# A change to a kernel

A Trainium2 kernel in raw Bass. Each change is traced through the code before it is run; then its result is given, and at the end why.

## The inputs

From the reference program:

~~~python
D_MODEL = 1024
BATCH = 1
SEQ = 256
DEPTH = 2
GRID_W = 64
CTX_LEN = 256
ROPE_BASE = 10000.0
NORM_EPS = 1e-6
LB_FLOOR = 1e-30
Q_BLOCK = 128
CHUNK = 64
GLA_HEADS = 4
GLA_DK = 32
GLA_DV = 64
GLA_GATE_RANK = 16
GLA_GATE_NORM = 16.0
HG_HEADS = 4
HG_DIM = 64
MLA_HEADS = 4
MLA_Q_RANK = 192
MLA_KV_RANK = 128
MLA_NOPE = 64
MLA_ROPE = 32
MLA_DV = 64
DIFF_HEADS = 4
DIFF_DQK = 32
DIFF_DV = 64
PEER_HEADS = 8
PEER_NKEYS = 128
PEER_N_EXPERTS = PEER_NKEYS * PEER_NKEYS
PEER_DQ = 256
PEER_TOPK = 16
TOKEN_BLOCK = 128
GLA_COLS = (GLA_HEADS * GLA_DK, GLA_HEADS * GLA_DK, GLA_HEADS * GLA_DV, GLA_HEADS * GLA_DV, GLA_GATE_RANK, GLA_GATE_RANK)
HG_COLS = (HG_HEADS * HG_DIM,) * 5
MLA_COLS = (MLA_Q_RANK, MLA_KV_RANK, MLA_ROPE)
DIFF_COLS = (DIFF_HEADS * 2 * DIFF_DQK, DIFF_HEADS * 2 * DIFF_DQK, DIFF_HEADS * DIFF_DV)
MIXER_COLS = (sum(GLA_COLS), sum(HG_COLS), sum(MLA_COLS), sum(DIFF_COLS))
IN_COLS = sum(MIXER_COLS)
~~~

The reference program's inputs, by name, type and shape:

~~~text
x: float32 [1, 256, 1024]
c: float32 [1, 1024]
ctx: float32 [1, 256, 1024]
c_ctx: float32 [1024]
ada_w: float32 [2, 1024, 6144]
ada_b: float32 [2, 6144]
norm_mix_g: float32 [2, 1024]
norm_ffn_g: float32 [2, 1024]
w_in: float32 [2, 1024, 3200]
w_out: float32 [2, 1024, 1024]
gla_gate_w: float32 [2, 2, 16, 128]
gla_gate_b: float32 [2, 2, 128]
gla_norm_g: float32 [2, 64]
hgrn_lb_raw: float32 [2, 256]
hgrn_norm_g: float32 [2, 64]
mla_q_norm_g: float32 [2, 192]
mla_kv_norm_g: float32 [2, 128]
mla_w_uq: float32 [2, 192, 384]
mla_w_ukv: float32 [2, 128, 512]
diff_lambda: float32 [2, 4, 32]
diff_norm_g: float32 [2, 64]
peer_wq: float32 [2, 1024, 2048]
peer_keys: float32 [2, 8, 2, 128, 128]
peer_u: float32 [2, 16384, 1024]
peer_v: float32 [2, 16384, 1024]
final_norm_g: float32 [1024]
~~~

## The kernel

This version passes the check below. Parts that the changes do not touch are left out, as marked.

~~~python
from contextlib import ExitStack
import itertools
import math
import numpy as np
import concourse.bass as bass
from concourse import mybir
F32 = mybir.dt.float32
F32R = mybir.dt.float32r
U32 = mybir.dt.uint32
BF16 = mybir.dt.bfloat16
I32 = mybir.dt.int32
ALU = mybir.AluOpType
ACT = mybir.ActivationFunctionType
AX = mybir.AxisListType.X
P = 128
BANK = 512
EPS = 1e-6
D_MODEL = 1024
DC = D_MODEL // P
CTX = 256
SEQ = 256
T = CTX + SEQ
TT = T // P
DEPTH = 2
GRID_W = 64
ROPE_BASE = 10000.0
GLA_DK = 32
# ... lines 28 to 33 left out
MLA_DQ = MLA_NOPE + MLA_ROPE
DIFF_DQK = 32
GATE0 = 0
HQ = 4
GQ, GK = 6, 7
HZ = 8
CQ0, CQ1, CKV = 12, 13, 14
DQ, DK = 15, 17
FM = 19
# ... lines 43 to 53 left out
PH = 8
NKEY = 128
TOPK = 16
GROWS = 8
TB = 64
STAT = 7
# ... lines 60 to 62 left out
class Chain:
    def __init__(self, sem):
        self.sem, self.n = sem, 0
# ... lines 66 to 71 left out
def f32(ap):
    return ap.bitcast(F32)
# ... lines 74 to 77 left out
def bc(ap, axis, n):
    ap = ap.unsqueeze(axis)
    shape = list(ap.shape)
    shape[axis] = n
    return ap.to_broadcast(shape)
# ... lines 83 to 87 left out
def build(nc, d, out):
    ctx = ExitStack()
    layer_sems = []
    def sem(name):
        layer_sems.append(nc.alloc_semaphore(name=name))
        return layer_sems[-1]
    def clear_layer_sems():
# ... lines 95 to 102 stand in the diff
        mods = [sb(ctx, f"mod{l}", [P, 6 * DC, 2]) for l in range(DEPTH)]
        ident = sb(ctx, "ident", [P, P])
        ones = sb(ctx, "ones", [P, P])
        meanD = sb(ctx, "meanD", [P, P])
# ... lines 107 to 118 left out
        epscol = sb(ctx, "epscol", [P, 1])
        dve_chain = Chain(ctx.enter_context(nc.semaphore("dve_chain")))
        ada_slab_in = [ctx.enter_context(nc.semaphore(f"ada_slab_in{r}")) for r in range(2)]
        ada_bias_in, ada_zeroed, ada_row_mm, ada_row_ev, ada_col_mm, ada_added = (
            ctx.enter_context(nc.semaphore(f"ada_{x}")) for x in ("bias_in", "zeroed", "row_mm", "row_ev", "col_mm", "added"))
        ada_before = [0, 0, 0]
        class AdaPart:
            def __init__(self, st, l, first, n, banks, slabs=None, row=None):
# ... lines 127 to 132 left out
                if slabs is None:
                    ada_before[2] += n
                    own = sb(st, f"{tag}_slab", [P, 2, DC, BANK])
# ... lines 136 to 142 left out
            def load(self, sp, i):
                c = self.first + i
                if i == 0:
                    sp.dma_start(self.bias[:], d["ada_b"][self.l, :, 4 * c:4 * (c + self.n)]).then_inc(ada_bias_in, 16)
                if i >= self.ring:
                    sp.wait_ge(ada_row_mm, self.chunks0 + i - self.ring + 1)
                src = d["ada_w"][self.l, :, c * BANK:(c + 1) * BANK].rearrange("(k p) n -> p k n", p=P)
                sp.dma_start(self.slabs[i % self.ring], src).then_inc(self.slab_in[i % self.ring], 16)
            def clear(self, dve):
                for r in range(1 if self.single else 2):
                    zeroed = nc.vector.memset(ps[:, self.banks[r], :], 0.0)
                zeroed.then_inc(ada_zeroed, 1)
# ... lines 155 to 187 left out
        def phase_start(l, first, n, slabs, row, sq, weights, gain, w_in, g_in):
# ... lines 189 to 194 left out
            with ExitStack() as st:
                ada = AdaPart(st, l, first, n, (0, 1, 2), slabs, row)
                with nc.Block() as block:
# ... lines 198 to 222 left out
                    def _(act):
                        act.wait_ge(c_in, 16)
                        nc.scalar.activation(silu_c[:], cvec[:], ACT.Silu).then_inc(c_done, 1)
                        act.wait_ge(x_in, 16)
                        for k in range(DC):
                            nc.scalar.activation(sq[k], xT[:, k, :], ACT.Square).then_inc(sq_done, 1)
                        for i in range(n):
                            ada.evac(act, i)
                    @block.vector
                    def _(dve):
                        ada.clear(dve)
                        nc.vector.memset(ones[:], 1.0)
                        nc.vector.memset(meanD[:], 1.0 / D_MODEL).then_inc(mean_set, 1)
                        nc.vector.memset(onecol[:], 1.0)
                        nc.vector.memset(epscol[:], EPS)
                        ada.add_bias(dve)
        class QueryWeights:
            RW = 4
            def __init__(self, st, l):
# ... lines 242 to 251 stand in the diff
                for c in range(self.RW):
                    self.load(sp, c)
                sp.dma_start(self.kT[:], d["keysT"][self.l]).then_inc(self.k_in, 16)
            def high(self, act, c):
                act.wait_ge(self.w_in[c % self.RW], 16 * (c // self.RW + 1))
                nc.scalar.activation(self.wh[:, c % 2], self.slab[:, c % self.RW], ACT.Copy).then_inc(self.hi_done, 1)
            def low(self, pool, c):
# ... lines 259 to 357 stand in the diff
            NT = 2 * TT
            order = [HZ, HZ + 1, HZ + 2, HZ + 3, CQ1] + [c for c in range(FM) if c not in (HZ, HZ + 1, HZ + 2, HZ + 3, CQ1)]
            w_in = [sem(f"proj_w_in{l}_{r}") for r in range(RW)]
            t_in = [sem(f"projt_w_in{l}_{r}") for r in range(2)]
            hi_done, lo_done, mm_done, ev_done, thi_done, tlo_done, tmm_done, tend = (
                sem(f"proj_{x}{l}") for x in ("hi", "lo", "mm", "ev", "thi", "tlo", "tmm", "tend"))
            loaded, z_done, z_read, e_ready, e_done, f_ready, l_done = (
                sem(f"gates_{x}{l}") for x in ("loaded", "z_done", "z_read", "e_ready", "e_done", "f_ready", "l_done"))
            g_in, sq_done, sum_done, root_done, scaled, full_hi, full_lo0, full_lo1, shifted = (
                sem(f"norm_mix{l}_{x}") for x in ("g_in", "sq", "sum", "root", "scaled", "hi", "lo0", "lo1", "shifted"))
            own = [lo if c in (0, 1, 2, 3, HQ, HQ + 1, GQ, CQ0, DQ, DQ + 1) else 0 for c in range(FM)]
# ... lines 369 to 371 left out
            with ExitStack() as st:
                slab = sb(st, f"proj_slab{l}", [P, RW, DC, P])
                wh = sb(st, f"proj_wh{l}", [P, WB, DC, P], F32R)
                wl = sb(st, f"proj_wl{l}", [P, WB, DC, P], F32R)
# ... lines 376 to 380 left out
                gain = sb(st, f"norm_mix{l}_g", [P, DC])
                amp = sb(st, f"norm_mix{l}_amp", [P, DC, 2])
                rstd = tslab[:, 0, 0:T]
# ... lines 384 to 469 left out
                        def high(p):
                            act.wait_ge(w_in[p % RW], 16 * (p // RW + 1))
                            if p >= WB:
                                act.wait_ge(mm_done, p - WB + 1)
                            nc.scalar.activation(wh[:, p % WB], slab[:, p % RW], ACT.Copy).then_inc(hi_done, 1)
# ... lines 475 to 514 left out
                    def _(pool):
                        for j, k in enumerate(POOL_K):
                            pool.wait_ge(full_hi, k + 1)
                            for v, x, y, w in segments:
                                last = nc.gpsimd.tensor_scalar(mix[:, k, x:y], mix[:, k, x:y], mods[l][:, k, w:w + 1], None, ALU.add)
                            last.then_inc(shifted, 1)
                            pool.wait_ge(shifted, j + 1)
                            nc.gpsimd.tensor_tensor(hp[1][:, k, :], mix[:, k, :], f32(hp[0][:, k, :]), ALU.subtract).then_inc(full_lo0, 1)
# ... lines 523 to 592 left out
                        def low(p):
                            dve.wait_ge(hi_done, p + 1)
                            nc.vector.tensor_tensor(wl[:, p % WB], slab[:, p % RW], f32(wh[:, p % WB]), ALU.subtract).then_inc(lo_done, 1)
# ... lines 596 to 637 left out
        def phase_scan(l, lo, fm, tm, hk, cum, mix):
# ... lines 639 to 650 left out
            with ExitStack() as st:
# ... lines 652 to 687 left out
                with nc.Block() as block:
# ... lines 689 to 701 left out
                    def _(dve):
# ... lines 703 to 732 left out
                        def gather(pr):
                            for u, unit in enumerate(UNITS):
                                for m in range(2):
# ... lines 736 to 748 left out
                                    for j, (dr, i) in enumerate(unit):
                                        L = LEVELS[i]
# ... lines 751 to 919 left out
        def phase_attn(l, lo, fm, tm, mix, ada_part):
# ... lines 921 to 930 left out
            ND = HEADS * nt
# ... lines 932 to 1101 left out
                        def turn(n):
                            pe.wait_ge(diag_done, c0[n + 1])
                            if n >= 2:
                                pe.wait_ge(ptc_done, n - 1)
                            for s in range(keys_of[n] // P):
                                for c in range(ncomp[n]):
                                    mm = nc.tensor.matmul(ps[:, 4 + n % 2, s * P:(s + 1) * P], pr[:, n % 2, c, s * P:(s + 1) * P],
                                                          dg[:, n % 2, c, :], start=(c == 0), stop=(c == ncomp[n] - 1))
                            mm.then_inc(t_done, 1)
# ... lines 1111 to 1223 left out
        def add_gated(l, k, which, src, lo, hi=T):
            n = []
            for v, (a, b) in enumerate(((lo, min(CTX, hi)), (max(lo, CTX), hi))):
                if a < b:
                    w = 1 - v
                    n.append(nc.vector.scalar_tensor_tensor(out=xT[:, k, a:b], in0=src[:, a - lo:b - lo],
# ... lines 1230 to 1236 stand in the diff
            POOL_X = (4, 5, 2)
            RW = 4
            n = T - lo
            (loaded, sq_done, sum_done, root_done, inv_done, spread_mm, spread_used, mixed) = (
                sem(f"post_{x}{l}") for x in ("loaded", "sq", "sum", "root", "inv", "spread_mm", "spread_used", "mixed"))
            w_in = [sem(f"out_w_in{l}_{r}") for r in range(RW)]
# ... lines 1243 to 1254 stand in the diff
                xl = sb(st, f"out_xl{l}", [P, DC, n], F32R)
                sqn = sb(st, f"out_sq{l}", [P, 2, n])
                with nc.Block() as block:
                    @block.sync
                    def _(sp):
                        sp.dma_start(heads[:], d["heads"]).then_inc(loaded, 16)
                        sp.dma_start(back[:], d["heads_back"]).then_inc(loaded, 16)
                        sp.dma_start(g[:], d["g_head"][l]).then_inc(loaded, 16)
                        for c in range(DC):
# ... lines 1264 to 1269 stand in the diff
                            act.wait_ge(w_in[c % RW], 16 * (c // RW + 1))
                            if c >= 2:
                                act.wait_ge(mm_done, c - 1)
                            nc.scalar.activation(wh[:, c % 2], slab[:, c % RW], ACT.Copy).then_inc(hi_done, 1)
# ... lines 1274 to 1283 left out
                        nc.scalar.activation(rs[:, lo:], ps[0:12, 4, lo:], ACT.Sqrt, bias=epscol[0:12]).then_inc(root_done, 1)
                        high(0)
                        high(1)
                        for j, k in enumerate(chunks):
                            act.wait_ge(mixed, j + 1)
                            nc.scalar.activation(xh[:, k, :], mix[:, k, lo:], ACT.Copy).then_inc(xhi_done, 1)
                        for c in range(DC):
                            if c >= 2:
# ... lines 1292 to 1297 stand in the diff
                    def _(pool):
                        def low(c):
                            pool.wait_ge(hi_done, c + 1)
                            nc.gpsimd.tensor_tensor(wl[:, c % 2], slab[:, c % RW], f32(wh[:, c % 2]), ALU.subtract).then_inc(lo_done, 1)
                        def residue(k):
                            pool.wait_ge(xhi_done, ready.index(k) + 1)
                            nc.gpsimd.tensor_tensor(xl[:, k, :], mix[:, k, lo:], f32(xh[:, k, :]), ALU.subtract).then_inc(xlo_pool, 1)
                        residue(POOL_X[0])
                        residue(POOL_X[1])
                        low(0)
                        low(1)
# ... lines 1309 to 1314 stand in the diff
                            pe.wait_ge(next_sq, c + 1)
                            nc.tensor.matmul(ps[:, STAT, 0:n], meanD[:], sqn[:, c % 2, :], start=(c == 0), stop=(c == DC - 1)).then_inc(next_mm, 1)
                        pe.wait_ge(loaded, 48)
                        for j in range(6):
                            pe.wait_ge(sq_done, j + 1)
                            mm = nc.tensor.matmul(ps[0:12, 4, lo:], heads[:, j, :], sq[:, j, lo:], start=(j == 0), stop=(j == 5))
                        mm.then_inc(sum_done, 1)
# ... lines 1322 to 1344 left out
                    def _(dve):
# ... lines 1346 to 1354 left out
                        for j, c in enumerate(chunks):
                            dve.wait_ge(spread_mm, j + 1)
                            gain = nc.vector.scalar_tensor_tensor(out=mix[:, c, lo:], in0=mix[:, c, lo:], scalar=g[:, j // 2:j // 2 + 1],
                                                                  in1=ps[:, 5 + j % 2, lo:], op0=ALU.mult, op1=ALU.mult)
                            if c < 4:
                                gain.then_inc(spread_used, 1)
                                dve.wait_ge(spread_used, j + 1)
                                gain = nc.vector.tensor_tensor(mix[:, c, lo:], mix[:, c, lo:], fm[:, GATE0 + c, lo:], ALU.mult)
                            gain.then_inc(mixed, 1)
                            if j and chunks[j - 1] not in POOL_X:
                                residue(chunks[j - 1])
                        residue(chunks[5])
# ... lines 1367 to 1373 stand in the diff
            HP = 2 * PH
            w_in, k_in, hi_done, lo_done = q.w_in, q.k_in, q.hi_done, q.lo_done
# ... lines 1376 to 1378 left out
            neg_set, ranked, dist_done, spread_out, chosen = (sem(f"route_{x}{l}") for x in ("neg_set", "ranked", "dist", "spread_out", "chosen"))
            LONG, SHORT = 4, 4
            NLONG = LONG * TOPK
            NCAND = NLONG + (TOPK - LONG) * SHORT
            NG = 2
            HG = PH // NG
            HK = HG * TOPK
            HP_G = HP // NG
            with ExitStack() as st:
                slab, wh, wl, kT = q.slab, q.wh, q.wl, q.kT
                qT = sb(st, f"route_q{l}", [P, 2, n])
                s_sb = sb(st, f"route_s{l}", [P, 2, nt, NKEY])
                s2 = sb(st, f"route_s2{l}", [P, nt, NKEY])
                top = sb(st, f"route_top{l}", [P, nt, HP, TOPK])
                idx = sb(st, f"route_idx{l}", [P, NG, 2, nt, HG, TOPK], U32)
                cand = sb(st, f"route_cand{l}", [P, nt, NCAND])
# ... lines 1395 to 1403 stand in the diff
                by_slot = (spare[:], kT[:].rearrange("p c k -> p (c k)").bitcast(BF16).rearrange("p (a k) -> p a k", a=TOPK))
                bmax = sb(st, f"route_bmax{l}", [P, nt, PH])
                esum = sb(st, f"route_esum{l}", [P, nt, PH])
                negs = sb(st, f"route_negs{l}", [P, TOPK])
                ada = AdaPart(st, *ada_part, (5, 6, 7)) if ada_part else None
# ... lines 1409 to 1412 left out
                with nc.Block() as block:
                    @block.sync
                    def _(sp):
                        for c in range(HP):
                            if c >= RW:
                                sp.wait_ge(lo_done, c - RW + 1)
                                q.load(sp, c)
                            if c >= ADA0 + 2:
                                ada.load(sp, c - ADA0 - 2)
                        for i in range(with_q - 2, ada.n):
                            ada.load(sp, i)
                    @block.tensor
                    def _(pe):
                        def sub_scores(c):
# ... lines 1427 to 1430 left out
                            for t in range(nt):
                                mm = nc.tensor.matmul(ps[:, 2 + c % 2, t * P:(t + 1) * P], qT[:, c % 2, t * P:(t + 1) * P], kT[:, c, :],
                                                      start=True, stop=True)
                            mm.then_inc(s_mm, 1)
                        for c in range(HP):
                            pe.wait_ge(lo_done, c + 1)
# ... lines 1437 to 1442 stand in the diff
                            if c < 2:
                                sub_scores(c)
# ... lines 1445 to 1463 left out
                    def _(act):
# ... lines 1465 to 1475 left out
                        def distances(g, o, n):
                            act.wait_ge(ranked, g + 1)
                            for x in range(o, o + n):
                                j, a = x // TOPK, x % TOPK
                                last = nc.scalar.activation(dist[g][:, j, a], ranks[:, 1 + 2 * j],
                                                            ACT.Identity, bias=negs[:, a:a + 1])
                                if a == TOPK - 1:
                                    last.then_inc(dist_done, 1)
                        def by_slots(g, j):
# ... lines 1485 to 1490 stand in the diff
                            if 2 <= c < HP - 2:
                                w_hi(c + 2)
                            if c >= 2:
                                act.wait_ge(s_mm, c - 1)
                            nc.scalar.activation(qT[:, c % 2, :], ps[:, c % 2, 0:n], ACT.Copy).then_inc(q_ev, 1)
# ... lines 1496 to 1521 left out
                    def _(pool):
                        for c in range(2, HP):
                            pool.wait_ge(hi_done, c + 1)
                            nc.gpsimd.tensor_tensor(wl[:, c % 2], slab[:, c % RW], f32(wh[:, c % 2]), ALU.subtract).then_inc(lo_done, 1)
                    @block.vector
                    def _(dve):
# ... lines 1528 to 1563 left out
                        def pick(g, j):
# ... lines 1565 to 1570 left out
                            w = TOPK // 2 * nt * HK
                            while w > nt * HK:
                                step(nc.vector.tensor_tensor(d[:, 0:w], d[:, 0:w], d[:, w:2 * w], ALU.add))
# ... lines 1574 to 1580 stand in the diff
                            if c:
# ... lines 1582 to 1587 stand in the diff
                                long = cand[:, :, 0:NLONG].rearrange("p t (a b) -> p t a b", b=TOPK)
                                short = cand[:, :, NLONG:].rearrange("p t (a b) -> p t a b", b=SHORT)
                                nc.vector.tensor_tensor(long, bc(top[:, :, c - 1, 0:LONG], 3, TOPK), bc(top[:, :, c], 2, LONG), ALU.add)
                                step(nc.vector.tensor_tensor(short, bc(top[:, :, c - 1, LONG:], 3, SHORT),
# ... lines 1592 to 1609 left out
                        nc.vector.scalar_tensor_tensor(out=ctx_j, in0=ctx_i, scalar=float(NKEY), in1=ctx_j,
                                                       op0=ALU.mult, op1=ALU.add).then_inc(tr_in, 2)
# ... lines 1612 to 1614 left out
                        nc.vector.tensor_copy(iT[:], ps[:, 4, 0:2 * P])
                        dve.wait_ge(tr_mm, 2)
                        nc.vector.tensor_copy(jT[:], ps[:, 0, 0:2 * P])
# ... lines 1618 to 1624 stand in the diff
            HP = 2 * PH
            NS = PH * TOPK
            S = nt * NS
# ... lines 1628 to 1631 left out
            w_in, k_in, hi_done, lo_done = q.w_in, q.k_in, q.hi_done, q.lo_done
# ... lines 1633 to 1637 left out
            with ExitStack() as st:
                slab, wh, wl, kT = q.slab, q.wh, q.wl, q.kT
                qT = sb(st, f"route_q{l}", [P, 2, n])
                s_sb = sb(st, f"route_s{l}", [P, HP, nt, NKEY])
# ... lines 1642 to 1645 left out
                cand = sb(st, f"route_cand{l}", [P, TOPK, TOPK])
# ... lines 1647 to 1653 left out
                esum = sb(st, f"route_esum{l}", [P, nt * PH])
                einv = sb(st, f"route_einv{l}", [P, nt * PH])
                eid = sb(st, f"eid{l}", [P, S], U32)
                gate = sb(st, f"gate{l}", [P, S])
# ... lines 1658 to 1663 stand in the diff
                    return ps[:, 2 * t + k // 4, (k % 4) * P:(k % 4 + 1) * P]
                with nc.Block() as block:
                    @block.sync
                    def _(sp):
                        for c in range(RW, HP):
                            sp.wait_ge(lo_done, c - RW + 1)
                            q.load(sp, c)
                    @block.gpsimd
                    def _(pool):
                        for s in range(S):
                            if s >= R:
                                pool.wait_ge(slot_mm, s - R + 1)
                            if s % TOPK == 0:
                                pool.wait_ge(eid_done, s // TOPK + 1)
                            nc.gpsimd.indirect_dma_start(out=ring[:, s % R], out_offset=None, in_=d["uv_rows"],
                                                         in_offset=bass.IndirectOffsetOnAxis(ap=eid[:, s:s + 1], axis=0))\
                                .then_inc(row_in[s % R], 16)
                    @block.tensor
                    def _(pe):
# ... lines 1683 to 1691 left out
                        def query(c):
                            pe.wait_ge(lo_done, c + 1)
                            if c >= 2:
# ... lines 1695 to 1700 stand in the diff
                            if c == 1:
                                sub_scores(0)
# ... lines 1703 to 1732 left out
                    def _(act):
# ... lines 1734 to 1762 left out
                        def weights(s):
# ... lines 1764 to 1768 left out
                            for x in (s, s + 1):
                                nc.scalar.activation(dots[:, x:x + 1], dots[:, x:x + 1], ACT.Copy, scale=gate[:, x:x + 1]).then_inc(wt_done, 1)
                            for x in (s, s + 1):
# ... lines 1772 to 1774 left out
                                nc.scalar.activation(diag[:, x % DG], ident[:], ACT.Copy, scale=dots[:, x:x + 1]).then_inc(diag_done, 1)
                        def evac(t):
                            act.wait_ge(slot_mm, NS * (t + 1))
# ... lines 1778 to 1783 stand in the diff
                        exps(0)
                        queried(3)
# ... lines 1786 to 1802 left out
                    def _(dve):
# ... lines 1804 to 1869 left out
                        def low(c):
                            dve.wait_ge(hi_done, c + 1)
                            nc.vector.tensor_tensor(wl[:, c % 2], slab[:, c % RW], f32(wh[:, c % 2]), ALU.subtract).then_inc(lo_done, 1)
                        def dot(s):
                            dve.wait_ge(row_in[s % R], 16 * (s // R + 1))
                            row = ring[:, s % R, 0:D_MODEL]
                            nc.vector.tensor_tensor_reduce(out=row, in0=row, in1=hT[:, s // NS], scale=1.0, scalar=0.0,
                                                           op0=ALU.mult, op1=ALU.add, accum_out=dots[:, s:s + 1]).then_inc(dot_done, 1)
                        def add_back(t):
# ... lines 1879 to 1884 stand in the diff
                        low(3)
                        low(4)
                        invert(0)
                        routes = itertools.chain.from_iterable(route(j) for j in range(1, nt * PH))
# ... lines 1889 to 1901 left out
        def phase_experts(l, lo, hp, lent, hT, eid, gate, iT, jT, gT):
# ... lines 1903 to 1909 left out
            NS = PH * TOPK
            S = nt * NS
# ... lines 1912 to 1917 left out
            a_done, b_done, g_mm, g_ev, neg_done, dist_done, c_done = (
# ... lines 1919 to 1921 left out
            g_in = [sem(f"mixed_g_in{l}_{r}") for r in range(2)]
# ... lines 1923 to 1933 left out
            with ExitStack() as st:
# ... lines 1935 to 1952 left out
                with nc.Block() as block:
                    @block.sync
                    def _(sp):
                        def load(e):
                            if e >= SW:
                                sp.wait_ge(vlo, e - SW + 1)
                            sp.dma_start(blocks[:, e % SW], d["uv_dense"][e]).then_inc(block_in[e % SW], 16)
# ... lines 1960 to 2088 left out
                    def _(dve):
# ... lines 2090 to 2154 left out
                        for c in range(DC):
                            dve.wait_ge(out_mm, NKEY)
                            add_gated(l, c, 5, y_cols(c), CTX, T)
                        add_back(1)
# ... lines 2159 to 2164 stand in the diff
                    fm = sb(st1, f"fm{l}", [P, FM, T])
                    tm = sb(st1, f"tm{l}", [P, TT, TMC])
                    with ExitStack() as st2:
                        hk = sb(st2, f"hk{l}", [P, 4, T])
                        cum = sb(st2, f"cum{l}", [P, 6, TT, P + 1])
                        with ExitStack() as st3:
                            hp = [sb(st3, f"h_{x}{l}", [P, DC, T], F32R) for x in ("hi", "lo")]
# ... lines 2172 to 2180 stand in the diff
                    own = [sb(st, f"h2_{x}{l}", [P, DC, T - CTX], F32R) for x in ("hi", "lo")]
                else:
# ... lines 2183 to 2212 stand in the diff
                def _(sp):
                    sp.dma_start(out, y[:, :, CTX:T]).then_inc(stored, 16)
                    sp.wait_ge(stored, 16)
# ... lines 2216 to 2302 left out
~~~

## The check

Each version is built for the chip and then run in the instruction-level simulator with its race detector on. The run must end, and the outputs must be finite and agree with the reference within bounds. A version can fail by a data race, a semaphore race, a deadlock, NaN or inf, wrong values, a read of memory that it has not written, or a refusal by the build. The simulator fills memory that was never written with NaN and refuses most reads of bytes that still belong to an earlier tile.

## Change 1, to the kernel above

~~~diff
--- before.py
+++ after.py
@@ -95,8 +95,8 @@
         nc.clear_and_free_semaphores(layer_sems)
         layer_sems.clear()
         nc.all_engine_barrier()
-    def sb(st, name, shape, dt=F32):
-        return st.enter_context(nc.sbuf_tensor(name, shape, dt))
+    def sb(st, name, shape, dt=F32, side=None):
+        return st.enter_context(nc.sbuf_tensor(name, shape, dt, side=side))
     with ctx:
         ps = ctx.enter_context(nc.psum_tensor("ps", [P, 8, BANK], F32))
         xT = sb(ctx, "xT", [P, DC, T])
@@ -242,10 +242,10 @@
                 self.l = l
                 self.w_in = [sem(f"query_w_in{l}_{r}") for r in range(self.RW)]
                 self.k_in, self.hi_done, self.lo_done = (sem(f"query_{x}{l}") for x in ("k_in", "hi", "lo"))
-                self.slab = sb(st, f"route_slab{l}", [P, self.RW, DC, P])
-                self.wh = sb(st, f"route_wh{l}", [P, 2, DC, P], F32R)
-                self.wl = sb(st, f"route_wl{l}", [P, 2, DC, P], F32R)
-                self.kT = sb(st, f"route_keys{l}", [P, 2 * PH, NKEY])
+                self.slab = sb(st, f"route_slab{l}", [P, self.RW, DC, P], side="right")
+                self.wh = sb(st, f"route_wh{l}", [P, 2, DC, P], F32R, side="right")
+                self.wl = sb(st, f"route_wl{l}", [P, 2, DC, P], F32R, side="right")
+                self.kT = sb(st, f"route_keys{l}", [P, 2 * PH, NKEY], side="right")
             def load(self, sp, c):
                 sp.dma_start(self.slab[:, c % self.RW], d["w_pq"][self.l, c]).then_inc(self.w_in[c % self.RW], 16)
             def first_loads(self, sp):
@@ -259,99 +259,92 @@
                 pool.wait_ge(self.hi_done, c + 1)
                 nc.gpsimd.tensor_tensor(self.wl[:, c % 2], self.slab[:, c % self.RW], f32(self.wh[:, c % 2]),
                                         ALU.subtract).then_inc(self.lo_done, 1)
-        def phase_norm(name, gain, mod, which, lo, dst, parts=None, turned=None, summed=False, ahead=None):
-            n = T - lo
-            g_in, sq_done, sum_done, scaled = (sem(f"{name}_{x}") for x in ("g_in", "sq_done", "sum_done", "scaled"))
-            a_done, root_done, full_done, hi_done = (sem(f"{name}_{x}") for x in ("a_done", "root_done", "full_done", "hi_done"))
-            turn_mm = sem(f"{name}_turn_mm") if turned is not None else None
-            nturn = turned.shape[1] if turned is not None else 0
+        class FfnNorm:
+            def __init__(self, st, l, lo):
+                self.l, self.lo = l, lo
+                self.g_in, self.root_done, self.a_done, self.scaled, self.full_done = (
+                    sem(f"norm_ffn{l}_{x}") for x in ("g_in", "root", "a_done", "scaled", "full"))
+                self.hi_act, self.hi_dve, self.lo_done, self.turn_mm, self.turn_ev = (
+                    sem(f"norm_ffn{l}_{x}") for x in ("hi_act", "hi_dve", "lo", "turn_mm", "turn_ev"))
+                self.g = sb(st, f"norm_ffn{l}_g", [P, DC], side="right")
+                self.amp = sb(st, f"norm_ffn{l}_amp", [P, DC, 2], side="right")
+            def place(self, h, rstd, hi, low, turned):
+                self.h, self.rstd, self.hi, self.low, self.turned = h, rstd, hi, low, turned
+                self.ranges = [(a, b) for a, b in ((self.lo, CTX), (max(self.lo, CTX), T)) if a < b]
+            def load(self, sp):
+                sp.dma_start(self.g[:], d["norm_ffn_g"][self.l]).then_inc(self.g_in, 16)
+            def of_chunk(self, k):
+                return self.h[:, k, :].rearrange("p (a t) -> p a t", t=CTX)
+            def scalar(self, act):
+                mod = mods[self.l]
+                nc.scalar.activation(self.rstd, ps[:, STAT, 0:T - self.lo], ACT.Sqrt, bias=epscol[:]).then_inc(self.root_done, 1)
+                act.wait_ge(self.a_done, 1)
+                for k in range(DC):
+                    act.wait_ge(self.scaled, k // 2 + 1)
+                    for a, b in self.ranges:
+                        x = self.h[:, k, a - self.lo:b - self.lo]
+                        w = int(b <= CTX)
+                        full = nc.scalar.activation(x, x, ACT.Identity, bias=mod[:, 3 * DC + k, w:w + 1], scale=self.amp[:, k, w:w + 1])
+                    full.then_inc(self.full_done, 1)
+                    if k % 2:
+                        act.wait_ge(self.full_done, k)
+                        nc.scalar.activation(self.hi(k - 1), self.of_chunk(k - 1), ACT.Copy).then_inc(self.hi_act, 1)
+                for t in range(self.turned.shape[1]):
+                    for half in range(2):
+                        act.wait_ge(self.turn_mm, 2 * t + half + 1)
+                        nc.scalar.activation(self.turned[:, t, half * BANK:(half + 1) * BANK], ps[:, 4 + 2 * t + half, :],
+                                             ACT.Copy).then_inc(self.turn_ev, 1)
+            def turn(self, pe, k):
+                pe.wait_ge(self.full_done, k + 1)
+                for t in range(self.turned.shape[1]):
+                    mm = nc.tensor.transpose(ps[:, 4 + 2 * t + k // 4, (k % 4) * P:(k % 4 + 1) * P], self.h[:, k, t * P:(t + 1) * P], ident[:])
+                    if k % 4 == 3:
+                        mm.then_inc(self.turn_mm, 1)
+            def vector(self, dve):
+                dve.wait_ge(self.g_in, 16)
+                dve_chain(dve, nc.vector.tensor_scalar(self.amp[:], mods[self.l][:, 4 * DC:5 * DC, :], 1.0, None, ALU.add))
+                nc.vector.tensor_tensor(self.amp[:], self.amp[:], bc(self.g[:], 2, 2), ALU.mult).then_inc(self.a_done, 1)
+                dve.wait_ge(self.root_done, 1)
+                dve_chain(dve, nc.vector.reciprocal(self.rstd, self.rstd))
+                for k in range(0, DC, 2):
+                    nc.vector.tensor_tensor(self.h[:, k:k + 2, :], xT[:, k:k + 2, self.lo:T], bc(self.rstd, 1, 2), ALU.mult).then_inc(self.scaled, 1)
+                for k in range(1, DC, 2):
+                    dve.wait_ge(self.full_done, k + 1)
+                    nc.vector.tensor_copy(self.hi(k), self.of_chunk(k)).then_inc(self.hi_dve, 1)
+                    dve.wait_ge(self.hi_act, k // 2 + 1)
+                    nc.vector.tensor_tensor(self.low(k - 1), self.of_chunk(k - 1), f32(self.hi(k - 1)), ALU.subtract).then_inc(self.lo_done, 1)
+                    dve.wait_ge(self.hi_dve, k // 2 + 1)
+                    nc.vector.tensor_tensor(self.low(k), self.of_chunk(k), f32(self.hi(k)), ALU.subtract).then_inc(self.lo_done, 1)
+        def phase_final_norm(y):
+            lo, n = CTX, T - CTX
+            g_in, sq_done, sum_done, root_done = (sem(f"norm_final_{x}") for x in ("g_in", "sq_done", "sum_done", "root_done"))
             with ExitStack() as st:
-                g = sb(st, f"{name}_g", [P, DC])
-                amp = sb(st, f"{name}_amp", [P, DC, 2])
-                rstd = sb(st, f"{name}_rstd", [P, T])
+                g = sb(st, "norm_final_g", [P, DC])
+                rstd = sb(st, "norm_final_rstd", [P, n])
                 with nc.Block() as block:
                     @block.sync
                     def _(sp):
-                        sp.dma_start(g[:], gain).then_inc(g_in, 16)
-                        if ahead:
-                            ahead.first_loads(sp)
+                        sp.dma_start(g[:], d["final_norm_g"]).then_inc(g_in, 16)
                     @block.scalar
                     def _(act):
-                        for k in range(0 if summed else DC):
-                            nc.scalar.activation(dst[:, k, lo:T], xT[:, k, lo:T], ACT.Square).then_inc(sq_done, 1)
-                        if not summed:
-                            act.wait_ge(sum_done, 1)
-                        nc.scalar.activation(rstd[:, lo:T], ps[:, STAT, 0:n], ACT.Sqrt, bias=epscol[:]).then_inc(root_done, 1)
-                        if which is None:
-                            return
-                        if ahead:
-                            ahead.high(act, 0)
-                            ahead.high(act, 1)
-                        act.wait_ge(a_done, 1)
                         for k in range(DC):
-                            act.wait_ge(scaled, k // 2 + 1)
-                            for v, (a, b) in enumerate(((lo, CTX), (max(lo, CTX), T))):
-                                if a < b:
-                                    w = 1 - v
-                                    full = nc.scalar.activation(dst[:, k, a:b], dst[:, k, a:b], ACT.Identity,
-                                                                bias=mod[:, which * DC + k, w:w + 1], scale=amp[:, k, w:w + 1])
-                            full.then_inc(full_done, 1)
-                        for t in range(nturn):
-                            for half in range(2):
-                                act.wait_ge(turn_mm, 2 * t + half + 1)
-                                nc.scalar.activation(turned[:, t, half * BANK:(half + 1) * BANK], ps[:, 1 + 2 * t + half, :], ACT.Copy)
+                            nc.scalar.activation(y[:, k, lo:T], xT[:, k, lo:T], ACT.Square).then_inc(sq_done, 1)
+                        act.wait_ge(sum_done, 1)
+                        nc.scalar.activation(rstd[:], ps[:, STAT, 0:n], ACT.Sqrt, bias=epscol[:]).then_inc(root_done, 1)
                     @block.tensor
                     def _(pe):
-                        if not summed:
-                            for k in range(DC):
-                                pe.wait_ge(sq_done, k + 1)
-                                mm = nc.tensor.matmul(ps[:, STAT, 0:n], meanD[:], dst[:, k, lo:T],
-                                                      start=(k == 0), stop=(k == DC - 1))
-                            mm.then_inc(sum_done, 1)
-                        for t in range(nturn):
-                            for k in range(DC):
-                                pe.wait_ge(full_done, k + 1)
-                                mm = nc.tensor.transpose(ps[:, 1 + 2 * t + k // 4, (k % 4) * P:(k % 4 + 1) * P],
-                                                         dst[:, k, lo + t * P:lo + (t + 1) * P], ident[:])
-                                if k % 4 == 3:
-                                    mm.then_inc(turn_mm, 1)
+                        for k in range(DC):
+                            pe.wait_ge(sq_done, k + 1)
+                            mm = nc.tensor.matmul(ps[:, STAT, 0:n], meanD[:], y[:, k, lo:T], start=(k == 0), stop=(k == DC - 1))
+                        mm.then_inc(sum_done, 1)
                     @block.vector
                     def _(dve):
                         dve.wait_ge(g_in, 16)
-                        if which is not None:
-                            dve_chain(dve, nc.vector.tensor_scalar(
-                                amp[:], mod[:, (which + 1) * DC:(which + 2) * DC, :], 1.0, None, ALU.add))
-                            nc.vector.tensor_tensor(amp[:], amp[:], bc(g[:], 2, 2), ALU.mult).then_inc(a_done, 1)
                         dve.wait_ge(root_done, 1)
-                        dve_chain(dve, nc.vector.reciprocal(rstd[:, lo:T], rstd[:, lo:T]))
-                        if which is None:
-                            for k in range(DC):
-                                nc.vector.scalar_tensor_tensor(out=dst[:, k, lo:T], in0=xT[:, k, lo:T], scalar=g[:, k:k + 1],
-                                                               in1=rstd[:, lo:T], op0=ALU.mult, op1=ALU.mult)
-                            return
-                        for k in range(0, DC, 2):
-                            nc.vector.tensor_tensor(dst[:, k:k + 2, lo:T], xT[:, k:k + 2, lo:T],
-                                                    bc(rstd[:, lo:T], 1, 2), ALU.mult).then_inc(scaled, 1)
+                        dve_chain(dve, nc.vector.reciprocal(rstd[:], rstd[:]))
                         for k in range(DC):
-                            dve.wait_ge(full_done, k + 1)
-                            for a, b, hi, low in parts:
-                                copied = nc.vector.tensor_copy(hi[:, k, :], dst[:, k, a:b])
-                            copied.then_inc(hi_done, 1)
-                            if k % 2:
-                                dve.wait_ge(hi_done, k + 1)
-                                for a, b, hi, low in parts:
-                                    nc.vector.tensor_tensor(low[:, k, :], dst[:, k, a:b], f32(hi[:, k, :]), ALU.subtract)
-                    @block.gpsimd
-                    def _(pool):
-                        if which is None:
-                            return
-                        if ahead:
-                            ahead.low(pool, 0)
-                            ahead.low(pool, 1)
-                        for k in range(0, DC, 2):
-                            pool.wait_ge(hi_done, k + 1)
-                            for a, b, hi, low in parts:
-                                nc.gpsimd.tensor_tensor(low[:, k, :], dst[:, k, a:b], f32(hi[:, k, :]), ALU.subtract)
+                            nc.vector.scalar_tensor_tensor(out=y[:, k, lo:T], in0=xT[:, k, lo:T], scalar=g[:, k:k + 1],
+                                                           in1=rstd[:], op0=ALU.mult, op1=ALU.mult)
         def phase_proj(l, lo, hp, fm, tm, hk, cum, mix, summed):
             RW = 4
             WB = 3
@@ -1230,7 +1223,7 @@
                                                             scalar=mods[l][:, which * DC + k, w:w + 1], in1=xT[:, k, a:b],
                                                             op0=ALU.mult, op1=ALU.add))
             return n[-1]
-        def phase_out(l, lo, fm, mix):
+        def phase_out(l, lo, fm, mix, norm, q):
             lam_init = 0.8 - 0.6 * math.exp(-0.3 * l)
             chunks = [0, 1, 2, 3, 6, 7]
             ready = [4, 5] + chunks
@@ -1243,12 +1236,13 @@
             xhi_done, xlo_dve, xlo_pool, hi_done, lo_done, mm_done, ev_done, next_sq, next_mm = (
                 sem(f"out_{x}{l}") for x in ("xhi", "xlo_dve", "xlo_pool", "hi", "lo", "mm", "ev", "next_sq", "next_mm"))
             with ExitStack() as st:
-                sq = sb(st, f"post_sq{l}", [P, 6, T])
                 rs = sb(st, f"post_rs{l}", [12, T])
                 g = sb(st, f"post_g{l}", [P, 3])
                 heads = sb(st, f"post_heads{l}", [P, 6, 12])
                 back = sb(st, f"post_back{l}", [12, 6, P])
                 slab = sb(st, f"out_slab{l}", [P, RW, DC, P])
+                with ExitStack() as before:
+                    sq = sb(before, f"post_sq{l}", [P, 6, T])
                 wh = sb(st, f"out_wh{l}", [P, 2, DC, P], F32R)
                 wl = sb(st, f"out_wl{l}", [P, 2, DC, P], F32R)
                 xh = sb(st, f"out_xh{l}", [P, DC, n], F32R)
@@ -1264,6 +1258,8 @@
                             if c >= RW:
                                 sp.wait_ge(lo_done, c - RW + 1)
                             sp.dma_start(slab[:, c % RW], d["w_out"][l, c]).then_inc(w_in[c % RW], 16)
+                        norm.load(sp)
+                        q.first_loads(sp)
                     @block.scalar
                     def _(act):
                         def high(c):
@@ -1292,6 +1288,8 @@
                                 high(c)
                             if c >= 2:
                                 next_square(c - 2)
+                        q.high(act, 0)
+                        q.high(act, 1)
                         next_square(DC - 2)
                         next_square(DC - 1)
                     @block.gpsimd
@@ -1309,6 +1307,8 @@
                         residue(POOL_X[2])
                         for c in range(2, DC):
                             low(c)
+                        q.low(pool, 0)
+                        q.low(pool, 1)
                     @block.tensor
                     def _(pe):
                         def next_sum(c):
@@ -1367,7 +1367,7 @@
                         for c in range(DC):
                             dve.wait_ge(mm_done, c + 1)
                             add_gated(l, c, 2, ps[:, c % 4, :], lo).then_inc(ev_done, 1)
-        def phase_route(l, lo, hp, q, ada_part, sparse, eid, gate, iT=None, jT=None, gT=None):
+        def phase_route(l, lo, hp, hT, norm, q, ada_part, sparse, eid, gate, iT=None, jT=None, gT=None):
             RW = q.RW
             nt = (T - lo) // P
             n = T - lo
@@ -1395,9 +1395,12 @@
                 best = sb(st, f"route_best{l}", [P, nt, PH, TOPK])
                 sel = sb(st, f"route_sel{l}", [P, NG, nt, HG, TOPK], U32)
                 ranks = sb(st, f"route_ranks{l}", [P, 4, nt * HK])
-                dist0 = sb(st, f"route_dist{l}", [P, 2, TOPK, nt * HK], BF16)
+                h2 = sb(st, f"h2{l}", [P, DC, n])
+                rstd = sb(st, f"norm_ffn{l}_rstd", [P, n])
+                norm.place(h2, rstd[:], lambda k: hp[:, 0, :, k, :], lambda k: hp[:, 1, :, k, :], hT)
+                dist0 = h2[:].rearrange("p a b -> p (a b)").bitcast(BF16).rearrange("p (j a k) -> p j a k", j=2, a=TOPK)
                 dist1 = slab[:].rearrange("p a b c -> p (a b c)").bitcast(BF16).rearrange("p (j a k) -> p j a k", j=2, a=TOPK)
-                dist = (dist0[:], dist1)
+                dist = (dist0, dist1)
                 found = sb(st, f"route_found{l}", [P, 3, nt, PH * TOPK])
                 places = found[:].rearrange("p a t k -> p (a t k)").bitcast(U32)[:, 0:4 * nt * HK].rearrange("p (a n) -> p a n", a=4)
                 spare = sb(st, f"route_spare{l}", [P, TOPK, nt * HK], BF16)
@@ -1437,6 +1440,9 @@
                             if c >= 2:
                                 pe.wait_ge(q_ev, c - 1)
                             for k in range(DC):
+                                if c == 0:
+                                    norm.turn(pe, k)
+                                    pe.wait_ge(norm.lo_done, k + 1)
                                 mm = product(nc, ps[:, c % 2, :].rearrange("p (a t) -> p a t", a=2), (wh[:, c % 2, k, :], wl[:, c % 2, k, :]),
                                              (hp[:, 0, :, k, :], hp[:, 1, :, k, :]), k == 0, k == DC - 1)
                             mm.then_inc(q_mm, 1)
@@ -1485,6 +1491,7 @@
                             f = idx[:, g, j].rearrange("p t h a -> p a (t h)")
                             nc.scalar.activation(by_slot[j].rearrange("p a (th k) -> p a th k", k=TOPK), bc(f, 3, TOPK),
                                                  ACT.Copy).then_inc(spread_out, 1)
+                        norm.scalar(act)
                         act.wait_ge(neg_set, 1)
                         for c in range(HP):
                             act.wait_ge(q_mm, c + 1)
@@ -1574,7 +1581,7 @@
                                 w //= 2
                             one, other = (d[:, x * w:(x + 1) * w].rearrange("p (t k) -> p t k", t=nt) for x in range(2))
                             return nc.vector.tensor_tensor(found[:, j, :, HK * g:HK * (g + 1)], one, other, ALU.add)
-                        ada.clear(dve)
+                        norm.vector(dve)
                         nc.vector.tensor_scalar(negs[:], iota[:, 0:TOPK], -1.0, None, ALU.mult).then_inc(neg_set, 1)
                         for c in range(HP):
                             dve.wait_ge(s_ev, c + 1)
@@ -1582,6 +1589,9 @@
                                 dve.wait_ge(s_used, c)
                             top16(lambda t: top[:, t, c], lambda t: idx[:, c // HP_G, c % 2, t, c % HP_G // 2], lambda t: s_sb[:, c % 2, t],
                                   lambda t: s2[:, t]).then_inc(s_used, 1)
+                            if c == 0:
+                                dve.wait_ge(norm.turn_ev, 4)
+                                ada.clear(dve)
                             if c % 2:
                                 h = c // 2
                                 dve.wait_ge(s_used, c + 1)
@@ -1618,7 +1628,7 @@
                         dve.wait_ge(tr_mm, 3)
                         nc.vector.tensor_copy(gT[:], ps[:, 3, 0:2 * P])
                         ada.add_bias(dve)
-        def phase_stream(l, lo, hp, hT, q):
+        def phase_stream(l, lo, hp, hT, norm, q):
             RW = q.RW
             nt = (T - lo) // P
             n = T - lo
@@ -1658,6 +1668,8 @@
                 ring = sb(st, f"pair_ring{l}", [P, R, 2 * D_MODEL])
                 dots = sb(st, f"pair_dots{l}", [P, S])
                 diag = sb(st, f"pair_diag{l}", [P, DG, P])
+                h2 = s_sb[:].rearrange("p c t k -> p (c t k)")[:, DC * n:2 * DC * n].rearrange("p (c t) -> p c t", t=n)
+                norm.place(h2, cand[:].rearrange("p a b -> p (a b)"), lambda k: hp[0][2][:, k:k + 1, :], lambda k: hp[0][3][:, k:k + 1, :], hT)
                 def of_head(x, j):
                     return x[:, TOPK * j:TOPK * (j + 1)]
                 def turned(t, k):
@@ -1695,6 +1707,9 @@
                                 pe.wait_ge(q_ev, c - 1)
                             for a, b, hi, low in hp:
                                 for k in range(DC):
+                                    if c == 0:
+                                        norm.turn(pe, k)
+                                        pe.wait_ge(norm.lo_done, k + 1)
                                     mm = product(nc, ps[:, c % 2, a - lo:b - lo], (wh[:, c % 2, k, :], wl[:, c % 2, k, :]),
                                                  (hi[:, k, :], low[:, k, :]), k == 0, k == DC - 1)
                             mm.then_inc(q_mm, 1)
@@ -1778,6 +1793,7 @@
                             for half in range(2):
                                 nc.scalar.activation(hT[:, t, half * BANK:(half + 1) * BANK], ps[:, 4 + 2 * t + half, :],
                                                      ACT.Copy).then_inc(acc_ev, 1)
+                        norm.scalar(act)
                         queried(0)
                         queried(1)
                         queried(2)
@@ -1879,6 +1895,7 @@
                             for k in range(DC):
                                 dve.wait_ge(tr_mm, 2 * t + k // 4 + 1)
                                 add_gated(l, k, 5, turned(t, k), lo + t * P, lo + (t + 1) * P)
+                        norm.vector(dve)
                         low(2)
                         for _ in route(0):
                             pass
@@ -2159,6 +2176,7 @@
         for l in range(DEPTH):
             last_layer = l == DEPTH - 1
             lo = CTX if last_layer else 0
+            right = ExitStack()
             with ExitStack() as st:
                 mix = sb(st, f"mix{l}", [P, DC, T])
                 with ExitStack() as st1:
@@ -2172,9 +2190,9 @@
                             phase_proj(l, lo, hp, fm, tm, hk, cum, mix, l == 0)
                         phase_scan(l, lo, fm, tm, hk, cum, mix)
                     phase_attn(l, lo, fm, tm, mix, (0, 4, 8) if l == 0 else None)
-                    if not last_layer:
-                        clear_layer_sems()
-                    phase_out(l, lo, fm, mix)
+                    clear_layer_sems()
+                    norm, q = FfnNorm(right, l, lo), QueryWeights(right, l)
+                    phase_out(l, lo, fm, mix, norm, q)
             with ExitStack() as st:
                 nt = 2
                 if last_layer:
@@ -2183,30 +2201,20 @@
                     both = sb(st, f"h2_both{l}", [P, 2, 2, DC, CTX], F32R)
                 hT = sb(st, f"hT{l}", [P, nt, D_MODEL])
                 if last_layer:
-                    hp = [(CTX, T, *own)]
-                    clear_layer_sems()
-                    q = QueryWeights(st, l)
-                    with ExitStack() as st1:
-                        h2 = sb(st1, f"h2{l}", [P, DC, T])
-                        phase_norm(f"norm_ffn{l}", d["norm_ffn_g"][l], mods[l], 3, lo, h2, hp, hT, True, q)
-                    phase_stream(l, lo, hp, hT, q)
+                    phase_stream(l, lo, [(CTX, T, *own)], hT, norm, q)
+                    right.close()
                 else:
                     eid = sb(st, f"eid{l}", [P, nt, PH * TOPK], U32)
                     gate = sb(st, f"gate{l}", [P, nt, PH * TOPK])
                     with ExitStack() as st1:
                         iT, jT, gT = (sb(st1, f"{x}T{l}", [P, T - CTX]) for x in "ijg")
-                        with ExitStack() as st2:
-                            hp = [(CTX * i, CTX * (i + 1), both[:, 0, i], both[:, 1, i]) for i in range(2)]
-                            q = QueryWeights(st2, l)
-                            with ExitStack() as st3:
-                                h2 = sb(st3, f"h2{l}", [P, DC, T])
-                                phase_norm(f"norm_ffn{l}", d["norm_ffn_g"][l], mods[l], 3, lo, h2, hp, hT, True, q)
-                            phase_route(l, lo, both, q, (l + 1, 0, 12), nt, eid, gate, iT, jT, gT)
+                        phase_route(l, lo, both, hT, norm, q, (l + 1, 0, 12), nt, eid, gate, iT, jT, gT)
+                        right.close()
                         phase_experts(l, CTX, [both[:, i, 1] for i in range(2)], [both[:, i, 0] for i in range(2)], hT, eid, gate, iT, jT, gT)
             clear_layer_sems()
         with ExitStack() as st:
             y = sb(st, "y", [P, DC, T])
-            phase_norm("norm_final", d["final_norm_g"], None, None, CTX, y)
+            phase_final_norm(y)
             stored = sem("stored")
             with nc.Block() as block:
                 @block.sync
~~~

### Trace

1. Hunks in order.
- `sb` gains `side`.
- `QueryWeights` puts slab, wh, wl and kT on the right side.
- `phase_norm` becomes `FfnNorm` (g, amp; semaphores g_in, root, a_done, scaled, full, hi_act, hi_dve, lo, turn_mm, turn_ev; PSUM banks 4 to 7) and `phase_final_norm`.
- `phase_out` takes `norm, q`, closes `sq` early so later tensors cover its bytes, and adds `norm.load`, `q.first_loads`, `q.high` and `q.low`.
- `phase_route` adds h2 and rstd, makes `dist0` a view of h2, interleaves `norm.turn` in the c == 0 products, puts `norm.scalar` on ACT and `norm.vector` on DVE, and moves `ada.clear` behind `turn_ev` >= 4.
- `phase_stream` does the same with h2 inside `s_sb` and rstd inside `cand`.
- The layer driver creates `right`, clears semaphores before `phase_out` for both layers, and closes `right` after route or stream.

2. Right-side space. Slab is 4*8*128*4 = 16384 bytes, wh and wl are 8192 each, kT is 16*128*4 = 8192, and g plus amp are 96: 41056 bytes beside mix, fm and tm. TMC and several persistent tensors are left out, so the total in `phase_out` cannot be formed. How the builder treats `side` is not shown either. This stays open.

3. `sq` shared with wh and wl. Could wh be written while the head sums still read sq? sq is 6*512*4 = 12288 bytes, so it covers wh (8192) and the first 4096 bytes of wl if placed in sequence. PE reads sq in six matmuls, the last doing `mm.then_inc(sum_done, 1)`. ACT issues `high(0)` after the Sqrt of `ps[0:12, 4, lo:]`, which needs that sum; its wait is in left-out lines. wl follows `hi_done`. With that wait, the overlap is ordered; xh lies beyond sq.

4. Queries prepared in `phase_out`. `q.high(act, 0)` waits `w_in[0]` >= 16, `q.low(pool, 0)` waits `hi_done` >= 1, and the loads come from SP after all w_out loads. Nothing earlier in that block waits on them. The block ends before route reads them, where PE also waits `lo_done` >= 1. No cycle appears here.

5. Norm inputs. `g_in` gets 16 from one DMA and DVE waits 16. The amp add is chained, and amp's multiply raises `a_done`, which ACT waits. The Sqrt reads bank 7 left by `phase_out`, raises `root_done`, and DVE takes the reciprocal under `dve_chain` before the scaling. With n = 512, `bc(rstd, 1, 2)` is [128, 2, 512], matching `h[:, k:k+2, :]`. For stream, `cand` is 16*16 = 256 = n. Shapes agree.

6. Chunk handshake, k = 0, 1. DVE scales chunks 0 and 1, `scaled` = 1. ACT applies the affine to chunk 0 (`full_done` 1) and chunk 1 (2), waits `full_done` >= 1, writes hi(0) and raises `hi_act` to 1. DVE waits `full_done` >= 2, writes hi(1), waits `hi_act` >= 1, writes low(0) (`lo_done` 1), waits `hi_dve` >= 1, writes low(1) (2). Middle, k = 5: `full_done` >= 6, `hi_act` >= 3. Last, k = 7: `full_done` >= 8, `hi_act` >= 4, `lo_done` reaches 8. PE's `pe.wait_ge(norm.lo_done, k + 1)` names exactly the low chunk it needs. ACT waits on nothing from PE before chunk 7's affine, so this section cannot lock.

7. The transpose counts. `turned` is hT with shape [128, 2, 1024], so t runs 0, 1. `turn(pe, k)` runs t innermost and raises `turn_mm` when k % 4 == 3:
- k = 3, t = 0: bank 4 complete, `turn_mm` 1.
- k = 3, t = 1: bank 6 complete, `turn_mm` 2.
- k = 7, t = 0: bank 5 complete, `turn_mm` 3.
- k = 7, t = 1: bank 7 complete, `turn_mm` 4.

ACT evacuates with t outermost, `act.wait_ge(self.turn_mm, 2 * t + half + 1)`:
- (0, 0): waits 1, reads bank 4, complete.
- (0, 1): waits 2, reads `ps[:, 5, :]`, which is complete only at 3.
- (1, 0): waits 3, reads bank 6, complete at 2.
- (1, 1): waits 4, reads bank 7, complete.

The removed code ran all k for t = 0 before t = 1, where the formula matched: the loops were swapped and the wait was not.

8. Does any other line order the bank 5 read? ACT has by then issued all eight affines and the four hi copies, but those release PE and do not wait for it. PE's writes to bank 5 are the t = 0 transposes at k = 4 to 7. Each follows the previous chunk's `lo_done` wait and products, and signals ACT only at k = 7. Value 2 is reached after k = 3, so ACT's read is unordered with all four. `turn_ev` is raised after the read, and `q_mm` is waited only after `norm.scalar`. No other wait intervenes.

9. Is the overlap likely in time? PE at k = 4 needs `lo_done` >= 4 first and must issue the products for each chunk, while DVE performs three operations for every pair. ACT can be through its chunk loop and bank 4 while PE is still on k = 4 to 7. The Trainium skill's PSUM page says that a TensorE write and a ScalarE read of one bank and quadrant at once are a collision. Whatever the timing, the two accesses are unordered.

10. Remaining places. `dist0` overlays h2: 2*16*256*2 = 16384 = 8*512*4, and ACT writes it after q_mm, behind every lo_done. `ada.clear` on banks 5 to 7 follows `turn_ev` >= 4, so all evacuations precede it; PE's `ada_zeroed` wait is left out. Stream's h2 occupies elements 2048 to 4095 of `s_sb`, slots 8 to 15, used long after the norm. Stream calls the same `turn` and `scalar`, so bank 5 has the same fault in layer 1.

11. Forecast. The one fault established by printed lines is bank 5 read by ACT at `turn_mm` >= 2 while PE's transposes into it are unordered. It first arises in layer 0's route phase. Stale bytes in half of hT would follow, but the race detector should report first. Space and the unseen waits are lesser doubts. A data race is expected.

Verdict before the run: it fails with a data race (chance of passing: 4 in 100).

### Result

The version failed with a data race.

~~~text
PsumBankConflict: PSUM bank conflict (core 0): Activation READ(ps) and the earlier PE WRITE(ps) both use PSUM bank 5, partitions 0-31, and nothing orders them: the earlier instruction is PE instruction #2001 and engine Activation is only synchronized with PE instructions through #1987.
Prior Instruction I-4805 :  PE Matmult wait:S[norm_ffn0_full]>=7 out=[dt.float32@ps_set+2816:[[4096, 128], [1, 128]]] in=[dt.float32@ident_set:[[128, 128], [1, 128]], dt.float32@h20_set+3072:[[4096, 128], [1, 128]]] start_tensor_calc=True stop_tensor_calc=True is_transpose=True tile_size=(128, 128) tile_position=(0, 0) 
Current Instruction I-5545 : ACT Activation wait:S[norm_ffn0_turn_mm]>=2 out=[dt.float32@hT0_set+512:[[2048, 128], [1, 512]]] in=[dt.float32@ps_set+2560:[[4096, 128], [1, 512]], 0, 1, 0] func=ActivationFunctionType.Copy  update:S[norm_ffn0_turn_ev]++1
~~~

## Trying a fix

Steps 7 and 8 found this: the Activation read at ps_set+2560 is bank 5 for `hT0_set+512`, admitted at `norm_ffn0_turn_mm` >= 2, while nothing orders it after the PE transpose I-4805 of chunk 6 (`h20_set+3072`) into that bank. The wait must name bank 5's count, 3; both layers share `scalar`.

~~~diff
--- before.py
+++ after.py
@@ -290,7 +290,7 @@
                         act.wait_ge(self.full_done, k)
                         nc.scalar.activation(self.hi(k - 1), self.of_chunk(k - 1), ACT.Copy).then_inc(self.hi_act, 1)
-                for t in range(self.turned.shape[1]):
-                    for half in range(2):
-                        act.wait_ge(self.turn_mm, 2 * t + half + 1)
+                for half in range(2):
+                    for t in range(self.turned.shape[1]):
+                        act.wait_ge(self.turn_mm, self.turned.shape[1] * half + t + 1)
                         nc.scalar.activation(self.turned[:, t, half * BANK:(half + 1) * BANK], ps[:, 4 + 2 * t + half, :],
                                              ACT.Copy).then_inc(self.turn_ev, 1)
~~~

The evacuations now take banks 4, 6, 5 and 7 at counts 1, 2, 3 and 4, exactly the order in which `turn` completes them. No wait exceeds the total of four, and `turn_ev` still reaches 4 before `ada.clear`. PE needs none of these evacuations to finish its chunks, so no cycle arises. The remaining risk is a second fault in layer 1's unprinted waits or in shared storage that the first failure hid; it looks modest. Chance of passing: 84 in 100.

The patched version passed the check.

The run confirms the new counts and order in `scalar` for both layers and shows no second fault; the patched version was not run on a chip. The patch cures the fault: each evacuation now waits for the last transpose into its bank. It keeps the whole change and gives up only the early read, which was never safe. `phase_stream` calls the same `scalar`, so no other printed place needs mending.

## Why change 1 failed

The deciding rule is the count in the code: where nothing else orders the two, a wait protects the read of a bank only if the value it names cannot be reached before the last transpose into that bank has completed. The removed `phase_norm` ran all k for t = 0 before t = 1, which made the old formula true.

A chip would be harmed too: the read can take columns not yet transposed, and the Trainium skill's PSUM page makes a TensorE write and a ScalarE read of one bank and quadrant at once a collision with wrong data.

The trace in hindsight. The forecast was right. Step 7 decided it with the two count lists, and step 8 closed off other orderings.

Step 11 is false in "Stale bytes in half of hT": only bank 5 is read early, 512 of hT's 2048 columns, a quarter, since bank 6 is complete at 2. Step 10 is also false in "`ada.clear` on banks 5 to 7": the printed `clear` memsets `self.banks[r]` for r up to 1, so at most banks 5 and 6 of `(5, 6, 7)`; its point that the evacuations come first still holds.

The patched version settles step 2's open space and `side` doubt, and, for the simulator only, the `ada_zeroed` wait that step 10 left unseen. Step 3 rested on left-out lines for the Sqrt's wait on the head sums; the patched version passes with the same overlap. The failing version stopped in layer 0, so step 10's second instance, in `phase_stream`, was read from the code and not shown by that run.

To carry over. When a change alters the order in which a counting semaphore is raised, for instance by swapping loops, list which buffer each value completes and compare it with the consumer's wait formula, trip by trip.
